# A change to a kernel

A Trainium2 kernel in raw Bass for eight cores. Each change is traced through the code before it is run; then its result is given, and at the end why.

## The inputs

From the reference program:

~~~python
D_MODEL = 2048
BATCH = 2
SEQ = 4096
DEPTH = 1
N_MEM = 256
ATT_HEAD_DIM = 128
ATT_WIDTH = D_MODEL // 2
ATT_HEADS = ATT_WIDTH // ATT_HEAD_DIM
MOBA_BLOCK = 256
MOBA_TOPK = 3
Q_CHUNK = 64
SGU_WIDTH = D_MODEL // 2
SGU_CHUNK = 128
SGU_GROUP_DIM = 128
SGU_GROUPS = SGU_WIDTH // SGU_GROUP_DIM
MEM_HEADS = 4
MEM_WIDTH = D_MODEL // 2
MEM_HEAD_DIM = MEM_WIDTH // MEM_HEADS
N_BRANCH = 3
DN_ALPHA = (2 * DEPTH) ** 0.25
DN_BETA = (8 * DEPTH) ** -0.25
LN_EPS = 1e-5
IN_WIDTHS = (ATT_WIDTH, ATT_WIDTH, ATT_WIDTH, ATT_WIDTH,
             SGU_WIDTH, SGU_WIDTH, SGU_WIDTH,
             MEM_WIDTH, MEM_WIDTH,
             N_BRANCH * D_MODEL)
def setup_inputs(seed: int = 0) -> dict:
    key = jax.random.key(seed)
    ks = jax.random.split(key, 32)
    def nrm(k, shape, fan_in, scale=1.0):
        return jax.random.normal(k, shape, jnp.float32) * (scale * fan_in ** -0.5)
    in_scales = (1.0, 1.0, DN_BETA, 1.0, DN_BETA, DN_BETA, 1.0, 1.0, 1.0, 1.0)
    w_in = jnp.concatenate([nrm(ks[10 + i], (D_MODEL, w), D_MODEL, sc)
                            for i, (w, sc) in enumerate(zip(IN_WIDTHS, in_scales))], axis=1)
    return {
        'x': jax.random.normal(ks[0], (BATCH, SEQ, D_MODEL), jnp.float32),
        'mem': jax.random.normal(ks[1], (BATCH, N_MEM, D_MODEL), jnp.float32),
        'w_in': w_in,
        'w_mem_k': nrm(ks[2], (D_MODEL, MEM_WIDTH), D_MODEL),
        'w_mem_v': nrm(ks[3], (D_MODEL, MEM_WIDTH), D_MODEL, DN_BETA),
        'w_s': nrm(ks[4], (SGU_GROUPS, SGU_CHUNK, SGU_CHUNK), SGU_CHUNK),
        'b_s': 1.0 + 0.1 * jax.random.normal(ks[5], (SGU_GROUPS, SGU_CHUNK), jnp.float32),
        'ln_v_g': 1.0 + 0.02 * jax.random.normal(ks[6], (SGU_WIDTH,), jnp.float32),
        'ln_v_b': 0.02 * jax.random.normal(ks[7], (SGU_WIDTH,), jnp.float32),
        'w_branch_attn': nrm(ks[8], (ATT_WIDTH, D_MODEL), ATT_WIDTH, DN_BETA),
        'w_branch_sgu': nrm(ks[9], (SGU_WIDTH, D_MODEL), SGU_WIDTH, DN_BETA),
        'w_branch_mem': nrm(ks[20], (MEM_WIDTH, D_MODEL), MEM_WIDTH, DN_BETA),
        'w_out': nrm(ks[21], (D_MODEL, D_MODEL), D_MODEL, DN_BETA),
        'ln_g': 1.0 + 0.02 * jax.random.normal(ks[22], (D_MODEL,), jnp.float32),
        'ln_b': 0.02 * jax.random.normal(ks[23], (D_MODEL,), jnp.float32),
    }
~~~

## The kernel

This version passes the check below. Parts that the changes do not touch are left out, as marked.

~~~python
import concourse.bass as bass
import concourse.mybir as mybir
import numpy as np
from contextlib import ExitStack
from concourse.bass_utils import run_bass_kernel_spmd
F32 = mybir.dt.float32
BF16 = mybir.dt.bfloat16
AF = mybir.ActivationFunctionType
ALU = mybir.AluOpType
AX = mybir.AxisListType
BIGM = 1.0e4
SCALE_A = 128.0 ** -0.5
# ... lines 13 to 15 left out
KB = 1024
class Sem:
    def __init__(self, handle, name, counts):
        self.handle, self.name, self.n = handle, name, 0
        self.known = counts.get(name)
        self.now = {}
    def up(self, *event, by=1):
        self.n += by
        self.now[event] = self.n
        return by
# ... lines 26 to 30 left out
    def wait_ge(self, sem, *event):
        v = sem.value(event)
        if v > self.past.get(sem.name, 0):
            self.h.wait_ge(sem.handle, v)
            self.past[sem.name] = v
class Banks:
    def __init__(self, known):
        self.known, self.now, self.emptied, self.turn = known, {}, {}, {}
    def take(self, pe, ring, tile, *emptied_by):
        i = self.turn.get(ring, 0)
        self.turn[ring] = i + 1
        bank = ring[i % len(ring)]
        for sem, *event in self.emptied.get(bank, ()):
            pe.wait_ge(sem, *event)
        self.emptied[bank] = emptied_by
        self.now[tile] = bank
        return bank
    def of(self, *tile):
        return self.known[tile] if self.known else 0
def attention_units():
    units = []
    for half in range(2):
# ... lines 53 to 65 left out
UNITS = attention_units()
NU = len(UNITS)
# ... lines 68 to 76 stand in the diff
def build(counts, places):
    nc = bass.Bass("TRN2", target_bir_lowering=False)
    di = lambda name, shape: nc.dram_tensor(name, shape, F32, kind="ExternalInput").ap()
# ... lines 80 to 98 left out
    lnb_d = di("lnb", [1, 2048])
# ... lines 100 to 109 stand in the diff
        def sem(name):
            s = Sem(st.enter_context(nc.semaphore(name)), name, counts)
            sems.append(s)
            return s
# ... lines 114 to 120 stand in the diff
        trib = sbt("trib", [128, 128], BF16)
        past_s = sbt("past_s", [128, 8, 16], F32)
        pm1 = sbt("pm1", [128, 8, 16], F32)
# ... lines 124 to 131 stand in the diff
        otmp = sbt("otmp", [128, 512], F32)
        bst = sbt("bst", [128, 8, 4, 6], F32)
        mvs = sbt("mvs", [128, 8, 2], F32)
        rstd = sbt("rstd", [128, 8], F32)
        nmr = sbt("nmr", [128, 8], F32)
        PS = [st.enter_context(nc.psum_tensor("ps%d" % i, [128, 512], F32)) for i in range(8)]
        def P(kb, n, dt=BF16):
            o = int(kb * 512)
            return R_P[:, o:o + n] if dt == BF16 else R_P[:, o:o + 2 * n].bitcast(F32)
        xT = R_XT[:, :].rearrange("p (k t) -> p k t", k=16)
# ... lines 142 to 166 stand in the diff
        sm = P(48, 128, F32).rearrange("p (t n) -> p t n", t=8)
        sel = P(48.5, 128, F32).rearrange("p (t n) -> p t n", t=8)
# ... lines 169 to 178 stand in the diff
        szc = [P(8 + 4 * i, 2048).rearrange("p (c t) -> p c t", c=2) for i in range(2)]
        gate = [P(16 + 4 * i, 1024, F32) for i in range(3)]
        wbr_sb = [[P(44 + 6 * p + 2 * br, 1024).rearrange("p (k n) -> p k n", k=8) for br in range(3)] for p in range(2)]
        m0, m1 = rden[:], otmp[:]
        wo_at = [[P(0, 8192), P(28, 8192), P(72, 6144), R_XT[:, 0:8192]][q].rearrange("p (k n) -> p k n", n=512) for q in range(4)]
# ... lines 184 to 188 left out
        l_ident, l_tri, l_trilf, l_wst, l_bs, l_memT = [sem("l_" + n) for n in "ident tri trilf wst bs memT".split()]
        l_past, l_addc, l_lnvg, l_lnvb, l_lng, l_lnb = [sem("l_" + n) for n in "past addc lnvg lnvb lng lnb".split()]
        l_xo = [sem("l_xo%d" % i) for i in range(9)]
        l_vg = [[sem("l_vg%d%d" % (half, i)) for i in range(9 - half)] for half in range(2)]
        l_wk = [sem("l_wk%d" % i) for i in range(8)]
        l_va = [[sem("l_va%d%d" % (i, j)) for j in range(2)] for i in range(2)]
        l_xc = [sem("l_xc%d" % i) for i in range(2)]
        l_ws = [sem("l_ws%d" % i) for i in range(4)]
        l_kt = [sem("l_kt%d" % i) for i in range(2)]
        l_vh = [sem("l_vh%d" % i) for i in range(2)]
# ... lines 199 to 214 stand in the diff
        dve_c, dve_kv, dve_sel, dve_msk, dve_fin, dve_ln, dve_mix, dve_mem, dve_mrg, dve_o, dve_vg = [
            sem("dve_" + n) for n in "c kv sel msk fin ln mix mem mrg o vg".split()]
# ... lines 217 to 227 left out
        for i, (n, c, _) in enumerate(W):
# ... lines 229 to 234 left out
        ALL8, SCORES, SIDE, PAIR = tuple(range(8)), (4, 5, 6, 7), (4, 5, 6, 7, 3), (6, 7)
        def pool_program(h):
# ... lines 237 to 288 left out
            def load_wo(q):
                for j in range(2):
# ... lines 291 to 294 left out
                    elif q == 2:
# ... lines 296 to 298 left out
            for c in range(4):
# ... lines 300 to 306 stand in the diff
            for fc in range(1, 16):
# ... lines 308 to 310 left out
                if fc in (3, 6, 9):
                    e.wait_ge(pe_mem, "pv", 3, 1, 1)
# ... lines 313 to 316 left out
        def sp_program(h):
            e = Engine(h)
            def load_kt(hd):
                h.dma_start(out=kt_sb[hd % 2], in_=kT_d[hd]).then_inc(l_kt[hd % 2].handle, l_kt[hd % 2].up(hd, by=16))
            def load_vh(hd):
                h.dma_start(out=vh_sb[hd % 2], in_=v_d[hd]).then_inc(l_vh[hd % 2].handle, l_vh[hd % 2].up(hd, by=16))
            def load_mask(hd, g):
                if hd >= 1:
                    e.wait_ge(dve_msk, hd - 1, max(i for i, u in enumerate(UNITS) if any(k[0] == g for k, _, _ in u[2])))
                e.wait_ge(st_sel, hd)
                src = sel_d[hd].rearrange("(n t) q -> n (t q)", t=8)[2 * g:2 * g + 2, 128 * g:1024].partition_broadcast(128)
                dst = mask[:, m_off[g]:m_off[g] + 2 * m_w[g]].rearrange("p (a w) -> p a w", a=2)
                h.dma_start(out=dst, in_=src).then_inc(l_mask[g].handle, l_mask[g].up(hd, by=16))
# ... lines 330 to 332 left out
            h.dma_start(out=lnvg_b, in_=lnvg_d.partition_broadcast(128)).then_inc(l_lnvg.handle, l_lnvg.up(by=16))
            h.dma_start(out=lnvb_b, in_=lnvb_d.partition_broadcast(128)).then_inc(l_lnvb.handle, l_lnvb.up(by=16))
# ... lines 335 to 339 left out
                h.dma_start(out=kT_d[hd][:, 0:1024], in_=kso[hd % 4]).then_inc(st_ko[hd % 4].handle, st_ko[hd % 4].up(hd, by=16))
# ... lines 341 to 346 stand in the diff
                e.wait_ge(act_kv, "k", g, 6)
                e.wait_ge(dve_kv, "k", g, 7)
                p0 = 1024 + 384 * g
                h.dma_start(out=kT_d[:, :, p0:p0 + 384].rearrange("h d t -> d h t"), in_=kst[g % 2]).then_inc(st_k[g % 2].handle, st_k[g % 2].up(g, by=16))
# ... lines 351 to 356 stand in the diff
                        s.handle, s.up(g, by=16))
                    if g == 7 and half == 0:
# ... lines 359 to 365 left out
                        h.dma_start(out=bsb, in_=bs_d.partition_broadcast(128)).then_inc(l_bs.handle, l_bs.up(by=16))
                        store_sel(h, e, 0)
                        for m in range(3):
                            load_mask(0, m)
            for half in range(2):
                e.wait_ge(st_vo[half])
# ... lines 372 to 411 stand in the diff
                    for br in range(3):
                        e.wait_ge(pe_br, 15, 1, br)
                h.dma_start(out=rr[tt], in_=xown[tt]).then_inc(l_rr[tt].handle, l_rr[tt].up(tt, by=16))
                if tt == 2:
                    h.dma_start(out=lng_b, in_=lng_d.partition_broadcast(128)).then_inc(l_lng.handle, l_lng.up(by=16))
                    h.dma_start(out=lnb_b, in_=lnb_d.partition_broadcast(128)).then_inc(l_lnb.handle, l_lnb.up(by=16))
# ... lines 418 to 430 left out
        def store_sel(h, e, hd):
            e.wait_ge(dve_sel, hd, "selT")
            h.dma_start(out=sel_d[hd], in_=selT).then_inc(st_sel.handle, st_sel.up(hd, by=16))
        def pe_program(h):
# ... lines 435 to 441 left out
            for part, pairs in enumerate(VG_PARTS):
                k0, k1 = 2 * pairs[0], 2 * pairs[-1] + 1
# ... lines 444 to 479 left out
            def proj(ring, name, c, half, ks=range(16)):
                sl = slot_of[name, c]
                if ks[0] == 0:
                    e.wait_ge(l_ws[sl], name, c)
                    if name in ("q", "qc"):
                        who = (act_kv if half == 0 else dve_kv, name, c, half)
                    else:
                        who = (act_proj, name, c, half)
                    bank_of[name] = banks.take(e, ring, (name, c, half), who)
                for kc in ks:
                    i = h.matmul(PS[bank_of[name]][:, :], lhsT=ws[sl][:, kc, :], rhs=xT[:, kc, half * 512:(half + 1) * 512], start=kc == 0, stop=kc == 15)
                if ks[-1] == 15:
                    i.then_inc(pe_proj.handle, pe_proj.up(name, c, half))
# ... lines 493 to 553 left out
            def score(hd, ui):
# ... lines 555 to 557 left out
                for (g, r), x0, x1 in UNITS[ui][2]:
                    k = k_pos(g, r) * 128
                    i = h.matmul(PS[b][:, c:c + x1 - x0], lhsT=kt_sb[hd % 2][:, k:k + 128], rhs=qT[hd % 2][:, x0:x1], start=True, stop=True)
                    c += x1 - x0
                i.then_inc(pe_att.handle, pe_att.up("s", hd, ui))
            def pv(hd, ui):
                half, g, parts = UNITS[ui]
# ... lines 565 to 621 stand in the diff
                    proj(SCORES, "z", nxt, 1)
# ... lines 623 to 631 left out
            def pv_c(hc, half, mt):
# ... lines 633 to 641 left out
                i = h.matmul(PS[2][:, :], lhsT=onesb[:], rhs=p, start=mt == 0, stop=mt == 1)
                i.then_inc(pe_mem.handle, pe_mem.up("pv", hc, half, mt))
# ... lines 644 to 649 stand in the diff
                for half in range(2):
                    for mt in range(2):
                        score_c(hc, half, mt)
                        proj(SIDE, *side[half], mt)
# ... lines 654 to 687 left out
        def act_program(h):
# ... lines 689 to 700 left out
            for hd in range(8):
# ... lines 702 to 704 left out
                h.copy(out=kso[hd % 4][:, 0:512], in_=PS[banks.of("ko", hd, 0)][:, :]).then_inc(act_kv.handle, act_kv.up("ko", hd))
# ... lines 706 to 708 left out
            for half in range(2):
                for tt in range(8):
                    if KV_ON_ACT(tt, half):
                        e.wait_ge(pe_kv, "vo", tt, half)
                        h.copy(out=vso[:, 4 * half:4 * half + 4, tt, :], in_=PS[banks.of("vo", tt, half)][:, :].rearrange("p (a b) -> p a b", a=4)).then_inc(
                            act_kv.handle, act_kv.up("vo", tt, half))
            def q_in(hd):
                if hd >= 2:
                    e.wait_ge(pe_att, "s", hd - 2, NU - 1)
                e.wait_ge(pe_proj, "q", hd, 0)
                h.copy(out=qT[hd % 2][:, 0:512], in_=PS[banks.of("q", hd, 0)][:, :]).then_inc(act_kv.handle, act_kv.up("q", hd, 0))
            def gated(name, c, dst, func):
                for half in range(2):
                    e.wait_ge(pe_proj, name, c, half)
                    h.activation(out=dst[:, half * 512:(half + 1) * 512], in_=PS[banks.of(name, c, half)][:, :], func=func).then_inc(
                        act_proj.handle, act_proj.up(name, c, half))
            for g in range(8):
# ... lines 726 to 737 left out
                e.wait_ge(dve_c, "wcb")
                e.wait_ge(pe_proj, "mk", g, 1)
                h.copy(out=mkT[:, g, :], in_=PS[banks.of("mk", g)][:, 0:256]).then_inc(act_mem.handle, act_mem.up("mk", g))
# ... lines 741 to 743 left out
                h.copy(out=mvt[g % 2], in_=PS[banks.of("mv", g)][:, 0:256]).then_inc(act_mem.handle, act_mem.up("mv", g))
                for half in range(2):
                    for t in range(3):
                        if KV_ON_ACT(t, half):
                            if g >= 2:
                                e.wait_ge(st_v[g % 2][half], g - 2)
                            e.wait_ge(pe_kv, "v", g, t, half)
                            h.copy(out=vst[g % 2][:, 4 * half:4 * half + 4, t, :], in_=PS[banks.of("v", g, t, half)][:, :].rearrange("p (a b) -> p a b", a=4)).then_inc(
                                act_kv.handle, act_kv.up("v", g, t, half))
            e.wait_ge(st_k[0], 6)
            e.wait_ge(st_k[1], 7)
            gated("zg", 0, szg, AF.Silu)
            gated("u", 0, gu, AF.Gelu_apprx_tanh)
            for half in range(2):
                e.wait_ge(st_v[0][half], 6)
            gated("z", 0, sz[0], AF.Silu)
            def qc_in(c):
                hc = c // 2
                if hc >= 2:
                    e.wait_ge(pe_mem, "s", hc - 2, 1, 1)
                elif hc == 0:
                    e.wait_ge(dve_mix, 7, 1, "y")
                e.wait_ge(pe_proj, "qc", c, 0)
                h.copy(out=qc[hc % 2][:, c % 2, 0:512], in_=PS[banks.of("qc", c, 0)][:, :]).then_inc(act_kv.handle, act_kv.up("qc", c, 0))
            for hd in range(8):
                nxt = hd + 1
                for ui, (half, g, parts) in enumerate(UNITS):
# ... lines 771 to 783 stand in the diff
                e.wait_ge(dve_mix, hd, 1, "y")
                gated("zg", nxt, szg, AF.Silu)
                gated("u", nxt, gu, AF.Gelu_apprx_tanh)
                if hd >= 1:
                    e.wait_ge(dve_fin, hd - 1, 1, "y")
# ... lines 789 to 794 left out
            def exp_c(hc, half, mt):
                k = hc * 4 + half * 2 + mt
# ... lines 797 to 803 stand in the diff
            def gate_in(br, fc, half):
                if fc >= 1:
                    e.wait_ge(dve_mrg, fc - 1, half, "m%d" % br)
                e.wait_ge(pe_proj, "g%d" % br, fc, half)
# ... lines 808 to 814 stand in the diff
                c = 2 * hc + 2
# ... lines 816 to 842 left out
                h.activation(out=rstd[:, tt:tt + 1], in_=mvs[:, tt, 1:2], func=AF.Sqrt, bias=LN_EPS, scale=1.0).then_inc(act_ln.handle, act_ln.up("o", tt))
# ... lines 844 to 849 stand in the diff
                        v = gv[:, tt, half * 512:(half + 1) * 512]
# ... lines 851 to 855 left out
                        h.tensor_tensor(out=v, in0=PS[banks.of("vg", part, tt, half)][:, :], in1=v, op=ALU.add).then_inc(dve_vg.handle, dve_vg.up(part, tt, half))
# ... lines 857 to 885 left out
            for hd in range(8):
                for half in range(2):
# ... lines 888 to 895 left out
                    h.reduce_sum(out=kms[:, hd, 16 * half:16 * half + 16:4], in_=ps[:, :].rearrange("p (a b) -> p a b", a=4), axis=AX.X).then_inc(
                        dve_kv.handle, dve_kv.up("kor", hd, half))
                norm_v(hd)
            for half in range(2):
                for tt in range(8):
                    if not KV_ON_ACT(tt, half):
                        e.wait_ge(pe_kv, "vo", tt, half)
                        h.tensor_copy(out=vso[:, 4 * half:4 * half + 4, tt, :], in_=PS[banks.of("vo", tt, half)][:, :].rearrange("p (a b) -> p a b", a=4)).then_inc(
                            dve_kv.handle, dve_kv.up("vo", tt, half))
            def q_in(hd):
                if hd >= 2:
                    e.wait_ge(pe_att, "s", hd - 2, NU - 1)
                e.wait_ge(pe_proj, "q", hd, 1)
                h.tensor_copy(out=qT[hd % 2][:, 512:1024], in_=PS[banks.of("q", hd, 1)][:, :]).then_inc(dve_kv.handle, dve_kv.up("q", hd, 1))
# ... lines 910 to 913 left out
            def past_scores(hd):
                up = lambda what: dve_sel.up(hd, what)
                e.wait_ge(pe_att, "sb", hd)
# ... lines 917 to 941 left out
            def turned_sel(hd):
# ... lines 943 to 945 left out
                h.tensor_copy(out=selT, in_=PS[banks.of("selT", hd)][:, 0:64].bitcast(BF16)).then_inc(dve_sel.handle, dve_sel.up(hd, "selT"))
            def memory_v(c):
                e.wait_ge(pe_mem, "mvT", c)
                h.tensor_copy(out=mvv[:, :, c * 128:(c + 1) * 128], in_=PS[banks.of("mvT", c)][:, 0:128].bitcast(BF16).rearrange("p (a b) -> p a b", a=2)).then_inc(
                    dve_mem.handle, dve_mem.up("mv", c))
            for g in range(8):
                if g == 7:
                    q_in(0)
                if g < 2:
                    for i in range(4):
# ... lines 956 to 961 stand in the diff
                    if hd % 2 == 1:
# ... lines 963 to 967 left out
                    h.reduce_sum(out=kms[:, hd, 4 * g + 1:4 * g + 4], in_=ps[:, 0:384].rearrange("p (a b) -> p a b", a=3), axis=AX.X).then_inc(
                        dve_kv.handle, dve_kv.up("kr", g, hd))
                if g == 7:
# ... lines 971 to 973 left out
                    h.tensor_scalar(out=kmb[:], in0=kmt[:], scalar1=1.0 / 256.0, scalar2=None, op0=ALU.mult).then_inc(dve_kv.handle, dve_kv.up("kmb"))
                for half in range(2):
                    for t in range(3):
# ... lines 977 to 980 left out
                        if not KV_ON_ACT(t, half):
                            if g >= 2:
                                e.wait_ge(st_v[g % 2][half], g - 2)
                            e.wait_ge(pe_kv, "v", g, t, half)
                            h.tensor_copy(out=vst[g % 2][:, 4 * half:4 * half + 4, t, :], in_=PS[banks.of("v", g, t, half)][:, :].rearrange("p (a b) -> p a b", a=4)).then_inc(
                                dve_kv.handle, dve_kv.up("v", g, t, half))
                        if g == 7 and (t, half) == (0, 1):
                            turned_sel(0)
            def mixed(g):
                for hb in range(2):
                    cs = slice(hb * 512, (hb + 1) * 512)
                    up = lambda what: dve_mix.up(g, hb, what)
# ... lines 993 to 1009 left out
            def seen(hd, ui):
                half, g, parts = UNITS[ui]
# ... lines 1012 to 1020 left out
                for n, ((kg, r), x0, x1) in enumerate(parts):
# ... lines 1022 to 1025 left out
                    if two:
                        v = p[:, c:c + 2 * w].rearrange("p (a b) -> p a b", a=2)
                        m = mask[:, o:o + w].unsqueeze(1).broadcast_to([128, 2, w])
                    else:
                        v, m = p[:, c:c + w], mask[:, o:o + w]
# ... lines 1031 to 1060 stand in the diff
                    e.wait_ge(pe_mem, "s", hc - 2, 1, 1)
                elif hc == 0:
                    e.wait_ge(dve_mix, 7, 1, "y")
                e.wait_ge(pe_proj, "qc", c, 1)
                h.tensor_copy(out=qc[hc % 2][:, c % 2, 512:1024], in_=PS[banks.of("qc", c, 1)][:, :]).then_inc(dve_kv.handle, dve_kv.up("qc", c, 1))
            for hd in range(8):
# ... lines 1067 to 1099 stand in the diff
                e.wait_ge(pe_mem, "pv", hc, half, 1)
                if half == 1:
                    e.wait_ge(dve_mem, hc, 0, "y1")
                elif hc >= 1:
                    e.wait_ge(dve_mem, hc - 1, 1, "y1")
                else:
                    e.wait_ge(dve_fin, 7, 1, "y")
                h.reciprocal(out=rden[:], in_=PS[2][:, :]).then_inc(dve_mem.handle, up("r"))
# ... lines 1108 to 1141 left out
            for tt, q in O_ORDER:
                r = rr[tt % 6]
                cs = slice(q * 512, (q + 1) * 512)
# ... lines 1145 to 1166 left out
        with nc.Block() as block:
            @block.sync
            def _(h):
                sp_program(h)
            @block.scalar
            def _(h):
                act_program(h)
            @block.vector
            def _(h):
                dve_program(h)
            @block.gpsimd
            def _(h):
                pool_program(h)
            @block.tensor
            def _(h):
                pe_program(h)
        return nc, {s.name: s.now for s in sems}, banks.now
def build_program():
    _, counts, places = build({}, {})
# ... lines 1186 to 1197 left out
    _CONST.update(ident=np.eye(128, dtype=np.float32), tril=(s <= t).astype(np.float32))
# ... lines 1199 to 1246 left out
def kernel(**inputs):
# ... lines 1248 to 1253 left out
    for c in range(8):
        b, own, _ = _core_rows(c)
# ... lines 1256 to 1259 left out
~~~

## The check

Each version is built for the chip and then run in the instruction-level simulator with its race detector on. The run must end, and the outputs must be finite and agree with the reference within bounds. A version can fail by a data race, a semaphore race, a deadlock, NaN or inf, wrong values, a read of memory that it has not written, or a refusal by the build. The simulator fills memory that was never written with NaN and refuses most reads of bytes that still belong to an earlier tile.

## Change 1, to the kernel above

~~~diff
--- before.py
+++ after.py
@@ -68,9 +68,21 @@
 LAST = {half: max(i for i, u in enumerate(UNITS) if u[0] == half) for half in range(2)}
 FIRST = {half: min(i for i, u in enumerate(UNITS) if u[0] == half) for half in range(2)}
 LAG = 4
-GROUP_ENDS = (11, 23, 39)
-def group_of(ui):
-    return sum(ui > end for end in GROUP_ENDS)
+VW = 132
+def out_place(t):
+    return (2, 129 * (t // 4)) if t % 4 == 3 else (t // 4, 129 * (t % 4))
+def out_steps():
+    first, last = {}, {}
+    for ui, (half, _, parts) in enumerate(UNITS):
+        for n, (_, x0, x1) in enumerate(parts):
+            for t in range(x0 // 128, x1 // 128):
+                first.setdefault((half, out_place(t)[0]), (ui, n, t))
+                last[half, out_place(t)[0]] = (ui, n, t)
+    return set(first.values()), set(last.values())
+OUT_FIRST, OUT_LAST = out_steps()
+SIDE_0 = {ui: 2 if ui % 2 == 0 and ui < 10 else 1 for ui in range(11)}
+SIDE_1 = {ui: 2 if ui % 2 == 1 and ui < 22 else 1 for ui in range(13, 24)}
+SIDE_2 = {ui: 2 if ui < 38 else 1 for ui in range(31, 40)}
 WARM = 48
 def k_pos(g, r):
     return g if r == 0 else 8 + 3 * g + r - 1
@@ -100,10 +112,8 @@
     ident_d = di("ident", [128, 128])
     out_d = nc.dram_tensor("out", [8, 128, 2048], F32, kind="ExternalOutput").ap()
     kT_d = nc.dram_tensor("kT_scr", [8, 128, 4096], BF16).ap()
-    v_d = nc.dram_tensor("v_scr", [8, 128, 32, 128], BF16).ap()
+    v_d = nc.dram_tensor("v_scr", [8, 128, 32, VW], BF16).ap()
     sel_d = nc.dram_tensor("sel_scr", [8, 128, 128], BF16).ap()
-    den_d = nc.dram_tensor("den_scr", [8, 2, 4, 512], F32).ap()
-    rec_d = nc.dram_tensor("rec_scr", [8, 2, 512], F32).ap()
     with ExitStack() as st:
         sbt = lambda name, shape, dt: st.enter_context(nc.sbuf_tensor(name, shape, dt))
         sems = []
@@ -114,7 +124,7 @@
         banks = Banks(places)
         R_XT = sbt("R_XT", [128, 16 * KB], BF16)
         R_Y = sbt("R_Y", [128, 24 * KB], BF16)
-        R_MG = sbt("R_MG", [128, 16 * KB], BF16)
+        R_MG = sbt("R_MG", [128, 8 * KB + 2 * 32 * VW], BF16)
         R_P = sbt("R_P", [128, 42 * KB], BF16)
         identb = sbt("identb", [128, 128], BF16)
         onesb = sbt("onesb", [128, 128], BF16)
@@ -124,8 +134,7 @@
         addc = sbt("addc_s", [128, 8, 16], F32)
         kms = sbt("kms", [128, 8, 32], F32)
         kmt = sbt("kmt", [128, 8, 16], F32)
-        dq = sbt("dq", [32, 2, 4, 16], F32)
-        rq = sbt("rq", [32, 2, 2, 16], F32)
+        rsum = sbt("rsum", [128, 2, 4], F32)
         kmb = sbt("kmb", [128, 8, 16], BF16)
         wcb = sbt("wcb", [128, 8, 128], BF16)
         rden = sbt("rden", [128, 512], F32)
@@ -142,25 +151,26 @@
         Y = R_Y[:, :].rearrange("p (c t) -> p c t", c=24)
         wk_at = lambda hd: R_Y[:, (0 if hd < 4 else 8192) + hd * 2048:(0 if hd < 4 else 8192) + (hd + 1) * 2048].rearrange("p (k n) -> p k n", k=16)
         wk_sb = [wk_at(hd) for hd in range(8)]
-        wB = R_MG[:, :].rearrange("p (h k n) -> p h k n", h=2, k=16)
-        merged = R_MG[:, :].rearrange("p (c t) -> p c t", c=16)
+        wB = R_MG[:, 0:16 * KB].rearrange("p (h k n) -> p h k n", h=2, k=16)
+        merged = R_MG[:, 0:16 * KB].rearrange("p (c t) -> p c t", c=16)
         ws = [P(60 + 4 * i, 2048).rearrange("p (k n) -> p k n", k=16) for i in range(4)]
         gv = P(0, 8192, F32).rearrange("p (t c) -> p t c", t=8)
         lnvg_b, lnvb_b, vn0 = P(60, 1024, F32), P(64, 1024, F32), P(68, 1024, F32)
         wst = P(76, 1024, F32).rearrange("p (g t) -> p g t", g=8)
         trilf = P(80, 128, F32)
         kso = [P(32 + 2 * i, 1024) for i in range(4)]
-        vso = P(40, 8192).rearrange("p (h t d) -> p h t d", h=8, t=8)
+        vso = P(40, 64 * VW).rearrange("p (h t d) -> p h t d", h=8, t=8)
         xc = [P(12 * i, 6144).rearrange("p (k t) -> p k t", k=16) for i in range(2)]
         kst = [P(32 + 6 * i, 3072).rearrange("p (h t) -> p h t", h=8) for i in range(2)]
-        vst = [P(44 + 6 * i, 3072).rearrange("p (h t d) -> p h t d", h=8, t=3) for i in range(2)]
+        vst = [P(44 + 6.1875 * i, 24 * VW).rearrange("p (h t d) -> p h t d", h=8, t=3) for i in range(2)]
         memT = P(24, 4096).rearrange("p (k m) -> p k m", k=16)
         m_w = [1024 - 128 * g for g in range(8)]
         m_off = [2 * sum(m_w[:g]) for g in range(8)]
         mask = P(0, 9216)
         bsb = P(24, 1024, F32)
         mvt = [otmp[:, 128 * i:128 * i + 128].bitcast(BF16) for i in range(2)]
-        pT = [P(kb, 512) for kb in (*range(28, 40), *range(18, 22))]
+        pT = [P(kb, 512) for kb in (*range(28, 40), *range(18, 21))]
+        identf = P(21, 128, F32)
         NP = len(pT)
         gu, szg = P(40, 1024), P(42, 1024)
         sz = [P(44 + 2 * i, 1024) for i in range(2)]
@@ -169,10 +179,10 @@
         top8 = P(49, 64, F32).rearrange("p (t e) -> p t e", t=8)
         selb, selT = P(49.25, 128), P(49.5, 128)
         mtmp = P(50, 512, F32)
-        dsb = [P(52 + 2 * i, 512, F32) for i in range(2)]
-        qT = [P(56 + 2 * i, 1024) for i in range(2)]
+        otok = [P(52 + 2 * i, 512, F32).rearrange("p (t d) -> p t d", t=4) for i in range(2)]
+        qT = [P(58 - 2 * i, 1024) for i in range(2)]
         kt_sb = [R_MG[:, i * 4096:(i + 1) * 4096] for i in range(2)]
-        vh_sb = [R_MG[:, 8192 + i * 4096:8192 + (i + 1) * 4096].rearrange("p (n d) -> p n d", n=32) for i in range(2)]
+        vh_sb = [R_MG[:, 8 * KB + i * 32 * VW:8 * KB + (i + 1) * 32 * VW].rearrange("p (n d) -> p n d", n=32) for i in range(2)]
         mkT = P(76, 2048).rearrange("p (c m) -> p c m", c=8)
         mvv = P(80, 2048).rearrange("p (t c) -> p t c", t=2)
         qc = [P(kb, 2048).rearrange("p (c t) -> p c t", c=2) for kb in (40, 4)]
@@ -199,16 +209,13 @@
         l_mask = [sem("l_mask%d" % g) for g in range(8)]
         l_wbr = [[sem("l_wbr%d%d" % (p, br)) for br in range(3)] for p in range(2)]
         l_wo = [[sem("l_wo%d%d" % (q, j)) for j in range(2)] for q in range(4)]
-        l_den = [sem("l_den%d" % i) for i in range(2)]
-        l_rec = [sem("l_rec%d" % i) for i in range(2)]
+        l_identf = sem("l_identf")
         l_rr = [sem("l_rr%d" % i) for i in range(6)]
         st_ko = [sem("st_ko%d" % i) for i in range(4)]
         st_vo = [sem("st_vo%d" % i) for i in range(2)]
         st_k = [sem("st_k%d" % i) for i in range(2)]
         st_v = [[sem("st_v%d%d" % (i, j)) for j in range(2)] for i in range(2)]
         st_sel = sem("st_sel")
-        st_den = [sem("st_den%d" % i) for i in range(2)]
-        st_rec = [sem("st_rec%d" % i) for i in range(2)]
         st_out = [[sem("st_out%d%d" % (i, j)) for j in range(4 if i == 1 else 2)] for i in range(6)]
         pe_kv, pe_proj, pe_att, pe_mix, pe_mem, pe_br, pe_o = [sem("pe_" + n) for n in "kv proj att mix mem br o".split()]
         act_kv, act_proj, act_exp, act_ln, act_mem, act_vg = [sem("act_" + n) for n in "kv proj exp ln mem vg".split()]
@@ -300,7 +307,7 @@
                 stream(("qc", 2 * c), ("qc", 2 * c + 1), ("zc", 2 * c), ("zc", 2 * c + 1))
                 if c == 1:
                     e.wait_ge(dve_fin, 7, 1, "y")
-                    e.wait_ge(pe_att, "pv", 7, group_of(NU - 1))
+                    e.wait_ge(pe_att, "pv", 7, NU - 1)
                     load_wbr(0)
                     load_wbr(1)
             stream(("g0", 0), ("g1", 0), ("g2", 0))
@@ -341,6 +348,7 @@
             for half in range(2):
                 e.wait_ge(act_kv, "vo", 6 if half == 0 else 7, half)
                 e.wait_ge(dve_kv, "vo", 7 if half == 0 else 6, half)
+                e.wait_ge(dve_c, "vso ones")
                 h.dma_start(out=v_d[4 * half:4 * half + 4, :, 0:8, :].rearrange("h p n d -> p h n d"), in_=vso[:, 4 * half:4 * half + 4]).then_inc(
                     st_vo[half].handle, st_vo[half].up(by=16))
             for g in range(8):
@@ -351,6 +359,7 @@
                 for half in range(2):
                     e.wait_ge(act_kv, "v", g, 2 if half == 0 else 1, half)
                     e.wait_ge(dve_kv, "v", g, 1 if half == 0 else 2, half)
+                    e.wait_ge(dve_c, "vst ones", g % 2)
                     n0 = 8 + 3 * g
                     s = st_v[g % 2][half]
                     h.dma_start(out=v_d[4 * half:4 * half + 4, :, n0:n0 + 3, :].rearrange("h p n d -> p h n d"), in_=vst[g % 2][:, 4 * half:4 * half + 4]).then_inc(
@@ -372,40 +381,19 @@
                 for p in range(2):
                     e.wait_ge(st_v[p][half], 6 + p)
             e.wait_ge(pe_kv, "v", 7, 2, 1)
+            h.dma_start(out=identf, in_=ident_d).then_inc(l_identf.handle, l_identf.up(by=16))
             load_vh(0)
             for g in range(3, 8):
                 load_mask(0, g)
-            def turn_sums(hd, half):
-                e.wait_ge(dve_fin, hd, half, "d")
-                s = st_den[half]
-                h.dma_start(out=den_d[hd, half], in_=dsb[half][0:128:32, :]).then_inc(s.handle, s.up(hd, by=16))
-                e.wait_ge(s, hd)
-                h.dma_start(out=dq[:, half], in_=den_d[hd, half].rearrange("j (p q) -> p j q", q=16)).then_inc(l_den[half].handle, l_den[half].up(hd, by=16))
-            def hand_round(hd, half):
-                e.wait_ge(dve_fin, hd, half, "r")
-                s = st_rec[half]
-                h.dma_start(out=rec_d[hd, half:half + 1].rearrange("o (p q) -> (o p) q", q=16), in_=rq[:, half, 1]).then_inc(s.handle, s.up(hd, by=16))
-                e.wait_ge(s, hd)
-                h.dma_start(out=dsb[half], in_=rec_d[hd, half].partition_broadcast(128)).then_inc(
-                    l_rec[half].handle, l_rec[half].up(hd, by=16))
-            for hd in range(8):
+            for hd in range(7):
                 nxt = hd + 1
-                turn_sums(hd, 0)
-                if nxt < 8:
-                    if hd >= 1:
-                        e.wait_ge(pe_att, "pv", hd - 1, group_of(NU - 1))
-                    load_kt(nxt)
-                    load_vh(nxt)
-                hand_round(hd, 0)
-                turn_sums(hd, 1)
-                if nxt < 8:
-                    store_sel(h, e, nxt)
-                    for g in range(3):
-                        load_mask(nxt, g)
-                hand_round(hd, 1)
-                if nxt < 8:
-                    for g in range(3, 8):
-                        load_mask(nxt, g)
+                if hd >= 1:
+                    e.wait_ge(pe_att, "pv", hd - 1, NU - 1)
+                load_kt(nxt)
+                load_vh(nxt)
+                store_sel(h, e, nxt)
+                for g in range(8):
+                    load_mask(nxt, g)
             e.wait_ge(pe_proj, "g2", 15, 1)
             for tt in range(6):
                 if tt == 2:
@@ -565,57 +553,51 @@
                 e.wait_ge(l_vh[hd % 2], hd)
                 if ui == FIRST[half]:
                     banks.take(e, (half,), ("o", hd, half), (dve_fin, hd, half, "o"))
+                    banks.take(e, (2,), ("o3", hd, half), (dve_fin, hd, half, "o3"))
                 e.wait_ge(dve_msk, hd, ui)
-                first, last = ui == FIRST[half], ui == LAST[half]
-                p, base = pT[(hd * NU + ui) % NP], 512 * half
+                p = pT[(hd * NU + ui) % NP]
                 c = 0
                 for n, ((kg, r), x0, x1) in enumerate(parts):
-                    end = last and n == len(parts) - 1
-                    h.matmul(PS[half][:, x0 - base:x1 - base], lhsT=vh_sb[hd % 2][:, k_pos(kg, r), :], rhs=p[:, c:c + x1 - x0], start=first and n == 0, stop=end)
-                    c += x1 - x0
-                if ui in GROUP_ENDS:
-                    sums(hd, GROUP_ENDS.index(ui))
-            def sums(hd, group):
-                u0, u1 = GROUP_ENDS[group - 1] + 1 if group else 0, GROUP_ENDS[group]
-                half = UNITS[u0][0]
-                base = 512 * half
-                if u0 == FIRST[half]:
-                    banks.take(e, (2,), ("d", hd, half), (dve_fin, hd, half, "d"))
-                for four in range(u0, u1 + 1, 4):
-                    for n in range(4):
-                        for j in range(4):
-                            _, g, parts = UNITS[four + j]
-                            if g is None and n == 0:
-                                x0, x1, c = base, base + 512, 0
-                            elif g is not None and n < len(parts):
-                                x0, x1, c = parts[n][1], parts[n][2], sum(b - a for _, a, b in parts[:n])
-                            else:
-                                continue
-                            p = pT[(hd * NU + four + j) % NP]
-                            i = h.matmul(PS[2][32 * j:32 * j + 32, x0 - base:x1 - base], lhsT=onesb[:, 0:32], rhs=p[:, c:c + x1 - x0],
-                                         start=four == FIRST[half] and n == 0, stop=four + 3 == LAST[half] and (g is None or n == len(parts) - 1))
-                i.then_inc(pe_att.handle, pe_att.up("pv", hd, group))
-            e.wait_ge(dve_c, "ones")
+                    for t in range(x0 // 128, x1 // 128):
+                        b, o = out_place(t)
+                        i = h.matmul(PS[b][:, o:o + 129], lhsT=p[:, c:c + 128], rhs=vh_sb[hd % 2][:, k_pos(kg, r), 0:129],
+                                     start=(ui, n, t) in OUT_FIRST, stop=(ui, n, t) in OUT_LAST)
+                        c += 128
+                i.then_inc(pe_att.handle, pe_att.up("pv", hd, ui))
+            def turn_out(ring, hd, half):
+                e.wait_ge(l_identf)
+                e.wait_ge(dve_fin, hd, half, "o")
+                e.wait_ge(dve_fin, hd, half, "o3")
+                b = banks.take(e, ring, ("oT", hd, half), (dve_fin, hd, half, "y"))
+                for t in range(4):
+                    i = h.transpose(out=PS[b][:, t * 128:(t + 1) * 128], in_=otok[half][:, t, :], identity=identf)
+                i.then_inc(pe_att.handle, pe_att.up("oT", hd, half))
+            def spread(ring, name, c, half, counts, ui):
+                if ui in counts:
+                    k0 = sum(n for u, n in counts.items() if u < ui)
+                    proj(ring, name, c, half, range(k0, k0 + counts[ui]))
             for hd in range(8):
                 nxt = hd + 1
                 early, late = (("q", nxt), ("zg", nxt)) if nxt < 8 else (("qc", 0), ("qc", 1))
                 for ui in range(NU):
                     score(hd, ui)
-                    if ui < 4:
-                        proj((3,), *early, 0, range(4 * ui, 4 * ui + 4))
-                    elif 6 <= ui < 22:
-                        proj((3,), *early, 1, range(ui - 6, ui - 5))
-                    elif ui == 27 and nxt < 8:
+                    spread((3,), *early, 0, SIDE_0, ui)
+                    spread((3,), *early, 1, SIDE_1, ui)
+                    spread((3,), *late, 0, SIDE_2, ui)
+                    if ui == 28 and nxt < 8:
                         block_scores((3,), nxt)
                     if ui >= LAG:
                         pv(hd, ui - LAG)
+                    if ui == 11 and hd >= 1:
+                        turn_out(SCORES, hd - 1, 1)
+                    if ui == 25:
+                        turn_out(SCORES, hd, 0)
                 for n in range(LAG):
-                    proj(SCORES, *late, 0, range(4 * n, 4 * n + 4))
+                    proj(SCORES, *late, 1, range(4 * n, 4 * n + 4))
                     pv(hd, NU - LAG + n)
-                proj(SCORES, *late, 1)
                 if nxt < 8:
+                    proj(SCORES, "u", nxt, 0)
                     transpose_sel(SCORES, nxt)
-                    proj(SCORES, "u", nxt, 0)
                     mix(SCORES, nxt)
                     proj(SCORES, "u", nxt, 1)
                     proj(SCORES, "z", nxt, 0)
@@ -644,6 +626,8 @@
             for c in range(2):
                 proj(SIDE, "zc", c, 0)
                 proj(SIDE, "zc", c, 1)
+                if c == 0:
+                    turn_out(SIDE, 7, 1)
             for hc in range(4):
                 c = 2 * hc + 2
                 side = [("qc", c), ("qc", c + 1), ("zc", c), ("zc", c + 1)] if hc < 3 else [("g0", 0), ("g1", 0), ("g2", 0)]
@@ -771,13 +755,16 @@
                     w = sum(x1 - x0 for _, x0, x1 in parts)
                     k = hd * NU + ui
                     if k >= NP:
-                        e.wait_ge(pe_att, "pv", (k - NP) // NU, group_of((k - NP) % NU))
+                        e.wait_ge(pe_att, "pv", (k - NP) // NU, (k - NP) % NU)
                     e.wait_ge(pe_att, "s", hd, ui)
                     h.activation(out=pT[k % NP][:, 0:w], in_=PS[banks.of("s", hd, ui)][:, 0:w], func=AF.Exp, scale=SCALE_A).then_inc(
                         act_exp.handle, act_exp.up(hd, ui))
-                    if ui == 3 and nxt < 8:
+                    if ui == 10 and nxt < 8:
+                        if nxt == 1:
+                            for half in range(2):
+                                e.wait_ge(st_v[1][half], 7)
                         q_in(nxt)
-                    if ui == 3 and nxt == 8:
+                    if ui == 10 and nxt == 8:
                         qc_in(0)
                 if nxt == 8:
                     break
@@ -797,7 +784,7 @@
                 if k >= 8:
                     e.wait_ge(pe_mem, "pv", hc - 2, half, mt)
                 else:
-                    e.wait_ge(pe_att, "pv", 7, group_of(NU - 1))
+                    e.wait_ge(pe_att, "pv", 7, NU - 1)
                 e.wait_ge(pe_mem, "s", hc, half, mt)
                 h.activation(out=pT[k % 8], in_=PS[banks.of("sc", hc, half, mt)][:, :], func=AF.Exp, scale=SCALE_C).then_inc(
                     act_mem.handle, act_mem.up(hc, half, mt))
@@ -808,7 +795,7 @@
                 h.activation(out=gate[br][:, half * 512:(half + 1) * 512], in_=PS[banks.of("g%d" % br, fc, half)][:, :], func=AF.Sigmoid).then_inc(
                     act_proj.handle, act_proj.up("g%d" % br, fc, half))
             qc_in(1)
-            e.wait_ge(pe_att, "pv", 7, group_of(NU - 1))
+            e.wait_ge(pe_att, "pv", 7, NU - 1)
             zc_in(0)
             zc_in(1)
             for hc in range(4):
@@ -844,6 +831,7 @@
         def dve_program(h):
             e = Engine(h)
             h.memset(onesb[:], 1.0).then_inc(dve_c.handle, dve_c.up("ones"))
+            h.memset(vso[:, :, :, 128:VW], 1.0).then_inc(dve_c.handle, dve_c.up("vso ones"))
             for part in range(1, 5):
                 for half in range(2):
                     for tt in range(8):
@@ -956,6 +944,7 @@
                         e.wait_ge(st_ko[i], 4 + i)
                     for half in range(2):
                         e.wait_ge(st_vo[half])
+                    h.memset(vst[g][:, :, :, 128:VW], 1.0).then_inc(dve_c.handle, dve_c.up("vst ones", g))
                 for hd in range(8):
                     ps = PS[banks.of("k", g, hd)]
                     e.wait_ge(pe_kv, "k", g, hd)
@@ -1031,30 +1020,26 @@
                     c += 2 * w if two else w
                     end = c == sum(b - a for _, a, b in parts)
                     h.tensor_tensor(out=v, in0=v, in1=m, op=ALU.mult).then_inc(dve_msk.handle, dve_msk.up(hd, ui) if end else dve_msk.up(hd, ui, n))
-            def take_sums(hd, half):
-                e.wait_ge(pe_att, "pv", hd, group_of(LAST[half]))
+            def divide(hd, half):
+                up = lambda what: dve_fin.up(hd, half, what)
+                o3 = 129 * half
+                e.wait_ge(pe_att, "pv", hd, LAST[half])
+                h.reciprocal(out=rsum[:, half, 0:3], in_=PS[half][:, 128:387:129]).then_inc(dve_fin.handle, up("r"))
+                h.reciprocal(out=rsum[:, half, 3:4], in_=PS[2][:, o3 + 128:o3 + 129]).then_inc(dve_fin.handle, up("r3"))
                 if hd >= 1:
-                    e.wait_ge(dve_fin, hd - 1, half, "o")
-                h.tensor_copy(out=dsb[half], in_=PS[2][:, :]).then_inc(dve_fin.handle, dve_fin.up(hd, half, "d"))
-            def invert_sums(hd, half):
-                if hd >= 1:
-                    e.wait_ge(st_rec[half], hd - 1)
-                e.wait_ge(l_den[half], hd)
-                h.reduce_sum(out=rq[:, half, 0], in_=dq[:, half].rearrange("p j q -> p q j"), axis=AX.X).then_inc(dve_fin.handle, dve_fin.up(hd, half, "q"))
-                e.wait_ge(dve_fin, hd, half, "q")
-                h.reciprocal(out=rq[:, half, 1], in_=rq[:, half, 0]).then_inc(dve_fin.handle, dve_fin.up(hd, half, "r"))
-            def finish(hd, half):
+                    e.wait_ge(pe_att, "oT", hd - 1, half)
+                e.wait_ge(dve_fin, hd, half, "r")
+                h.tensor_tensor(out=otok[half][:, 0:3, :], in0=PS[half][:, 0:387].rearrange("p (t d) -> p t d", t=3)[:, :, 0:128],
+                                in1=rsum[:, half, 0:3].unsqueeze(2).broadcast_to([128, 3, 128]), op=ALU.mult).then_inc(dve_fin.handle, up("o"))
+                e.wait_ge(dve_fin, hd, half, "r3")
+                h.tensor_scalar(out=otok[half][:, 3, :], in0=PS[2][:, o3:o3 + 128], scalar1=rsum[:, half, 3:4], scalar2=None, op0=ALU.mult).then_inc(
+                    dve_fin.handle, up("o3"))
+            def gate_out(hd, half):
                 cs = slice(half * 512, half * 512 + 512)
-                e.wait_ge(pe_att, "pv", hd, group_of(LAST[half]))
-                e.wait_ge(l_rec[half], hd)
-                if half == 1:
-                    e.wait_ge(dve_fin, hd, 0, "y")
-                elif hd >= 1:
-                    e.wait_ge(dve_fin, hd - 1, 1, "y")
-                h.tensor_tensor(out=otmp[:], in0=PS[half][:, :], in1=dsb[half], op=ALU.mult).then_inc(dve_fin.handle, dve_fin.up(hd, half, "o"))
-                e.wait_ge(dve_fin, hd, half, "o")
                 e.wait_ge(act_proj, "z", hd, 1)
-                h.tensor_tensor(out=Y[:, hd, cs], in0=otmp[:], in1=sz[hd % 2][:, cs], op=ALU.mult).then_inc(dve_fin.handle, dve_fin.up(hd, half, "y"))
+                e.wait_ge(pe_att, "oT", hd, half)
+                h.tensor_tensor(out=Y[:, hd, cs], in0=PS[banks.of("oT", hd, half)][:, :], in1=sz[hd % 2][:, cs], op=ALU.mult).then_inc(
+                    dve_fin.handle, dve_fin.up(hd, half, "y"))
             def qc_in(c):
                 hc = c // 2
                 if hc >= 2:
@@ -1067,33 +1052,32 @@
                 nxt = hd + 1
                 for ui in range(NU):
                     seen(hd, ui)
-                    if ui == LAST[0] + LAG:
-                        take_sums(hd, 0)
-                    if ui == 22 and nxt < 8:
+                    if ui == 1 and hd >= 1:
+                        divide(hd - 1, 1)
+                    if ui == 11 and hd >= 1:
+                        gate_out(hd - 1, 1)
+                    if ui == 17:
+                        divide(hd, 0)
+                    if ui == 24 and nxt < 8:
                         q_in(nxt)
-                    if ui == 22 and nxt == 8:
+                    if ui == 24 and nxt == 8:
                         qc_in(0)
-                    if ui == 10 and hd >= 1:
-                        finish(hd - 1, 1)
+                    if ui == 26:
+                        gate_out(hd, 0)
                     if nxt < 8:
-                        if ui == 36:
+                        if ui == 29:
                             past_scores(nxt)
                         elif ui == 38:
                             three_best(nxt)
                         elif ui == 39:
                             seen_blocks(nxt)
-                invert_sums(hd, 0)
-                take_sums(hd, 1)
                 if nxt < 8:
                     turned_sel(nxt)
-                else:
-                    qc_in(1)
-                finish(hd, 0)
-                invert_sums(hd, 1)
-                if nxt < 8:
                     mixed(nxt)
                 else:
-                    finish(hd, 1)
+                    divide(hd, 1)
+                    qc_in(1)
+                    gate_out(hd, 1)
             def finish_c(hc, half):
                 hs = slice(half * 512, (half + 1) * 512)
                 up = lambda what: dve_mem.up(hc, half, what)
~~~

### Trace

**Step 1. The diff, hunk by hunk.**
- Constants: `GROUP_ENDS` and `group_of` go. `VW`, `out_place`, `OUT_FIRST`/`OUT_LAST` and the side schedules come in.
- DRAM: `v_d` rows grow to 132; the `den_d` and `rec_d` scratch tensors go.
- SBUF: `R_MG` becomes 8192 + 8448 elements, `rsum` replaces `dq`/`rq`, `vso`/`vst` widen, `pT` drops to 15 slots, `identf` sits at P(21), `otok` replaces `dsb`, and `qT` swaps places.
- Semaphores: `l_identf` replaces the den/rec ones. Pool and ACT waits now name a unit instead of a group.
- SP: waits on the ones columns, a load of `identf`, and no round trip for the sums.
- PE: `pv` now has p stationary and V with a ones column moving. Banks 0, 1 and 2 hold outputs; `turn_out` is new.
- ACT: `q_in` moves to ui 10, with a wait on `st_v[1]`.
- DVE: ones memsets, and `divide`/`gate_out` at fixed unit numbers.

**Step 2. Side schedules.** `SIDE_0` gives 2 to ui 0,2,4,6,8 and 1 to the other six of 11: 16. `SIDE_1` covers 13..23: 2 for 13,15,17,19,21 and 1 for six: 16. `SIDE_2` covers 31..39: 2 for 31..37 (14) plus 1+1: 16. Each reaches kc 15, so each `pe_proj` increment is made.

**Step 3. Widened V.** `vso` is 8448 elements, 16.5 KB, 40..56.5. `vst[0]` is 44..50.1875 and `vst[1]` is 50.1875..56.375. Can `vst[1]` meet `qT[1]`, now at 56..58? ACT writes its first half, 56..57, and waits `st_v[1][half], 7` when `nxt == 1`. DVE writes 57..58, past 56.375. The ones columns are written by the two memsets, and both SP stores wait on those events. Whether something else occupies 40..56.5 at the first memset depends partly on loads left out; the printed `gv` (0..32), `kso` (32..40) and `ws` (from 60) stay clear.

**Step 4. `identf`.** P(21) lies in `xc[1]` (12..24). SP loads it after `e.wait_ge(pe_kv, "v", 7, 2, 1)`, and `turn_out` waits `l_identf`. `gate[1]` (20..24) overwrites it later, but ACT waits for `pe_proj` of "g1", issued on PE after `turn_out(SIDE, 7, 1)`. The Trainium skill's TensorE page says matmuls complete in program order, so this holds.

**Step 5. Accumulation in the output banks.** Tiles 0,1,2 go to bank 0 at 0,129,258; tile 3 to bank 2 at 0; tiles 4..6 to bank 1; tile 7 to bank 2 at 129. Does one start flag per (half, bank) suffice? The Trainium skill's PSUM page says `first_mm` clears the bits of the whole bank over the quadrants written, and a later matmul without it overwrites where the bit is clear. All outputs span 128 partitions, so the second and third tiles overwrite first and then add. Half 1's start in bank 2 clears half 0's bits, harmless if half 0 has finished; its data remain. The numbers are sound.

**Step 6. Who keeps DVE and PE apart in bank 2?** Both halves share it. At the first unit of each half `pv` runs
`banks.take(e, (2,), ("o3", hd, half), (dve_fin, hd, half, "o3"))`.
For half 1 the stored `emptied` entry is `(dve_fin, hd, 0, "o3")`, so PE waits for the last instruction of `divide(hd, 0)`. No collision, but the wait needs placing in time.

**Step 7. Where half 1 begins.** The body of `attention_units` is left out. The old code fixes it: each group ending at 11, 23, 39 takes its half from its first unit and subtracts one base, and the old bank 2 take needs `u0 == FIRST[half]`. So `FIRST[1]` is 12 or 24. Key group g is visible to query tiles from g on, so half 1 has more units than half 0, giving 12 and `LAST[0]` = 11.

**Step 8. PE by hand, hd = 0.** At ui 15: `score(0,15)`, then `pv(0,11)`, which signals the end of half 0. At ui 16: `score(0,16)`, a spread step, then `pv(0, 12)`. Since 12 == `FIRST[1]`, PE waits for `dve_fin` (0, 0, "o3"). `score(0,17)` comes only on the next trip, behind this wait.

**Step 9. DVE by hand.** The loop does `seen(hd, ui)` first and then `if ui == 17: divide(hd, 0)`. So `divide(0,0)` is behind `seen(0,17)`. `seen` multiplies `pT` in place, and `pv` waits on its `dve_msk` event. Its opening waits are left out, but the product must use the exponentials of unit 17. ACT writes those after `e.wait_ge(pe_att, "s", hd, ui)`, which is `score(0,17)`.

**Step 10. Does anything break the ring?** PE at `pv(0,12)` waits for DVE's "o3"; DVE at `seen(0,17)` waits for ACT's exp 17; ACT waits for `score(0,17)`; PE has not issued it. Could "o3" come from elsewhere? Only `divide` raises it, and for half 0 only at ui 17. Could PE already have passed that count? `dve_fin` starts at hd 0 with this very divide. If `FIRST[1]` were 24, `divide` at ui 17 would wait on `pv(0,23)`, which needs `dve_msk(0,23)` from later in DVE's queue: also a ring.

**Step 11. The rest, briefly.** Half 0 of the next head takes bank 2 at PE ui 4, while `divide(hd-1, 1)` is at DVE ui 1, so that pairing runs. `gate_out(hd,0)` at 26 follows `turn_out` at 25. `rsum` is guarded by the "r" and "r3" waits. The DVE operands take one tensor from PSUM each.

**Step 12. Weighing.** The layout and the flags hold where printed. The bank 2 hand-over is one unit too early on PE for a divide placed after unit 17 on DVE. It bites in the first head on every schedule. The forecast is a deadlock.

Verdict before the run: it deadlocks (chance of passing: 6 in 100).

### Result

The version was refused by the build.

~~~text
AssertionError: tensor_copy free size mismatch: AP[0] has 528 elements per partition, AP[1] has 512 elements per partition
  line 1169, in build_program: _, counts, places = build({}, {})
  line 1155, in build: @block.scalar
  line 1157, in _: act_program(h)
  line 697, in act_program: h.copy(out=vso[:, 4 * half:4 * half + 4, tt, :], in_=PS[banks.of("vo", tt, half)][:, :].rearrange("p (a b) -> p a b", a=4)).then_inc(
~~~

## Trying a fix

The build stops at the `h.copy` into `vso` in `act_program`: `AP[0]`, the output, has 528 elements per partition and `AP[1]`, the PSUM source, has 512. The change widened the last dimension of `vso` from 128 to `VW` = 132. The output slice spans four heads and that whole dimension, so 4 x 132 = 528; a bank holds 4 x 128 = 512. A repair has to name columns `0:128`, which also spares the ones columns. The DVE copy into `vso` and both copies into `vst` carry the same slip. The SP stores move whole rows and should keep 132. Narrowing the tiles would remove the ones column. Behind this refusal stands the ring of step 10: `pv(0, 12)` needs "o3" before `score(0, 17)` is issued, so `divide(hd, 0)` has to stand no later than after `seen(hd, 16)`.

~~~diff
--- before.py
+++ after.py
@@ -695,5 +695,5 @@
                     if KV_ON_ACT(tt, half):
                         e.wait_ge(pe_kv, "vo", tt, half)
-                        h.copy(out=vso[:, 4 * half:4 * half + 4, tt, :], in_=PS[banks.of("vo", tt, half)][:, :].rearrange("p (a b) -> p a b", a=4)).then_inc(
+                        h.copy(out=vso[:, 4 * half:4 * half + 4, tt, 0:128], in_=PS[banks.of("vo", tt, half)][:, :].rearrange("p (a b) -> p a b", a=4)).then_inc(
                             act_kv.handle, act_kv.up("vo", tt, half))
             def q_in(hd):
@@ -733,5 +733,5 @@
                                 e.wait_ge(st_v[g % 2][half], g - 2)
                             e.wait_ge(pe_kv, "v", g, t, half)
-                            h.copy(out=vst[g % 2][:, 4 * half:4 * half + 4, t, :], in_=PS[banks.of("v", g, t, half)][:, :].rearrange("p (a b) -> p a b", a=4)).then_inc(
+                            h.copy(out=vst[g % 2][:, 4 * half:4 * half + 4, t, 0:128], in_=PS[banks.of("v", g, t, half)][:, :].rearrange("p (a b) -> p a b", a=4)).then_inc(
                                 act_kv.handle, act_kv.up("v", g, t, half))
             e.wait_ge(st_k[0], 6)
@@ -889,5 +889,5 @@
                     if not KV_ON_ACT(tt, half):
                         e.wait_ge(pe_kv, "vo", tt, half)
-                        h.tensor_copy(out=vso[:, 4 * half:4 * half + 4, tt, :], in_=PS[banks.of("vo", tt, half)][:, :].rearrange("p (a b) -> p a b", a=4)).then_inc(
+                        h.tensor_copy(out=vso[:, 4 * half:4 * half + 4, tt, 0:128], in_=PS[banks.of("vo", tt, half)][:, :].rearrange("p (a b) -> p a b", a=4)).then_inc(
                             dve_kv.handle, dve_kv.up("vo", tt, half))
             def q_in(hd):
@@ -972,5 +972,5 @@
                                 e.wait_ge(st_v[g % 2][half], g - 2)
                             e.wait_ge(pe_kv, "v", g, t, half)
-                            h.tensor_copy(out=vst[g % 2][:, 4 * half:4 * half + 4, t, :], in_=PS[banks.of("v", g, t, half)][:, :].rearrange("p (a b) -> p a b", a=4)).then_inc(
+                            h.tensor_copy(out=vst[g % 2][:, 4 * half:4 * half + 4, t, 0:128], in_=PS[banks.of("v", g, t, half)][:, :].rearrange("p (a b) -> p a b", a=4)).then_inc(
                                 dve_kv.handle, dve_kv.up("v", g, t, half))
                         if g == 7 and (t, half) == (0, 1):
@@ -1057,5 +1057,5 @@
                     if ui == 11 and hd >= 1:
                         gate_out(hd - 1, 1)
-                    if ui == 17:
+                    if ui == 16:
                         divide(hd, 0)
                     if ui == 24 and nxt < 8:
~~~

All four copies now have 512 elements on both sides. `score(hd, 16)` precedes `pv(hd, 12)` on PE, and `pv(hd, 11)` precedes both, so `divide(hd, 0)` after `seen(hd, 16)` can run and release bank 2. No count or space changes. The risks left are the early memset of the `vso` ones at 40 to 56.5, whose earlier occupants, if any, are in left-out lines, and the ordering of the moved `qT`. A pass is somewhat more likely than not. Chance of passing: 62 in 100.

The patched version passed the check.

The pass confirms that `0:128` cures the size refusal; the program was not run on a chip. The move of `divide(hd, 0)` from `ui == 17` to `ui == 16` was not run alone, so its need is not proven. It rests on `FIRST[1]` = 12 and on what `seen` waits for, both partly in left-out lines. It adds no wait and gives up no part of the change. The printed lines show no fifth copy to mend.

## Why change 1 failed

The builder requires equal free sizes on the two sides of a copy; the rule comes from its message. Before the change the bare `:` was right because the last axis of `vso` and `vst` was 128 wide, as were the four pieces of a bank. The patched copies write the V columns alone and leave columns 128 to 131 to the memsets of ones.

On a chip. The build refuses this version, so no program exists and nothing reaches a chip.

The trace in hindsight. Step 3 went wrong by omission. It added up the bytes of the widened views and checked the memsets and stores, but never visited the PSUM copies that write the same views. Step 12's "The layout and the flags hold where printed" is therefore false.

The ring of steps 8 to 10 follows from the printed queues, given step 7's inferred `FIRST[1]` = 12 and the reading in step 9 that `seen` needs the exponentials. It is likely, but no run shows it: the build stopped first, and the patched version, which ran to its end, had `divide(hd, 0)` moved one unit earlier. Step 12's forecast of a deadlock was wrong too: the build refused the version while the instructions were emitted, so no run could deadlock. The counts in step 2 and the sizes in step 3 are right.

To carry over. When a change pads a buffer's inner axis, recount the elements per partition of every copy into or out of that buffer, above all the unedited ones that slice the axis with a bare `:`.
